# A change to a kernel

A Trainium2 kernel in Tile. Each change is traced through the code before it is run; then its result is given, and at the end why.

## The inputs

From the reference program:

~~~python
D_MODEL = 1024
BATCH = 1
SEQ = 2048
DEPTH = 1
CHUNK = 64
Q_BLOCK = 128
EPS = 1e-6
D_MIX = D_MODEL
M_HEADS = 4
M_WIDTH = D_MIX // 2
M_HEAD_DIM = M_WIDTH // M_HEADS
CONV_WIDTH = 4
A_HEADS = 4
A_WIDTH = D_MIX - M_WIDTH
A_HEAD_DIM = A_WIDTH // A_HEADS
A_QK_DIM = A_HEAD_DIM // 2
IN_SIZES = (2 * M_WIDTH, M_WIDTH, M_WIDTH, M_HEADS, M_HEADS, A_WIDTH, A_WIDTH, A_WIDTH)
IN_COLS = sum(IN_SIZES)
IN_SPLITS = tuple(int(s) for s in np.cumsum(IN_SIZES)[:-1])
N_GROUPS = 4
EXPERTS_PER_GROUP = 8
N_EXPERTS = N_GROUPS * EXPERTS_PER_GROUP
TOP_K = 2
D_EXPERT = D_MODEL // 2
MOE_BLOCK = 256
kernel_name = 'hymba_mlstm_diffattn_hmoe_block'
_drawn_inputs = setup_inputs
def setup_inputs(seed: int = 0) -> dict:
    key = jax.random.key(seed)
    ks = jax.random.split(key, 24)
    nrm = jax.random.normal
    f32 = jnp.float32
    L = DEPTH
    gain = lambda k, n: 1.0 + 0.01 * nrm(k, (L, n), f32)
    return {
        'x': nrm(ks[0], (BATCH, SEQ, D_MODEL), f32),
        'norm1_w': gain(ks[1], D_MODEL),
        'w_in': nrm(ks[2], (L, D_MODEL, IN_COLS), f32) * D_MODEL ** -0.5,
        'b_igate': 0.1 * nrm(ks[3], (L, M_HEADS), f32),
        'b_fgate': jnp.linspace(3.0, 6.0, M_HEADS, dtype=f32)[None, :] + 0.1 * nrm(ks[4], (L, M_HEADS), f32),
        'conv_w': nrm(ks[5], (L, CONV_WIDTH, 2 * M_WIDTH), f32) * CONV_WIDTH ** -0.5,
        'conv_b': 0.01 * nrm(ks[6], (L, 2 * M_WIDTH), f32),
        'm_norm_w': gain(ks[7], M_HEAD_DIM),
        'q_norm_w': gain(ks[8], A_QK_DIM),
        'k_norm_w': gain(ks[9], A_QK_DIM),
        'lambda_q1': 0.1 * nrm(ks[10], (L, A_QK_DIM), f32),
        'lambda_k1': 0.1 * nrm(ks[11], (L, A_QK_DIM), f32),
        'lambda_q2': 0.1 * nrm(ks[12], (L, A_QK_DIM), f32),
        'lambda_k2': 0.1 * nrm(ks[13], (L, A_QK_DIM), f32),
        'a_norm_w': gain(ks[14], A_HEAD_DIM),
        'w_out': nrm(ks[15], (L, D_MIX, D_MODEL), f32) * D_MIX ** -0.5,
        'norm2_w': gain(ks[16], D_MODEL),
        'w_group': nrm(ks[17], (L, D_MODEL, N_GROUPS), f32) * D_MODEL ** -0.5,
        'b_group': 0.01 * nrm(ks[18], (L, N_GROUPS), f32),
        'w_expert': nrm(ks[19], (L, D_MODEL, N_EXPERTS), f32) * D_MODEL ** -0.5,
        'b_expert': 0.01 * nrm(ks[20], (L, N_EXPERTS), f32),
        'w_gate': nrm(ks[21], (L, N_EXPERTS, D_MODEL, D_EXPERT), f32) * D_MODEL ** -0.5,
        'w_up': nrm(ks[22], (L, N_EXPERTS, D_MODEL, D_EXPERT), f32) * D_MODEL ** -0.5,
        'w_down': nrm(ks[23], (L, N_EXPERTS, D_EXPERT, D_MODEL), f32) * D_EXPERT ** -0.5,
    }
def setup_inputs(seed=0):
    import zlib
    import numpy as np
    out = dict(_drawn_inputs(seed))
    spreads = {}
    factors = {'b_igate': 64.0,
     'conv_b': 4.506,
     'm_norm_w': 3.869,
     'q_norm_w': 5.106,
     'k_norm_w': 4.231,
     'lambda_q1': 5.857,
     'a_norm_w': 4.498,
     'norm2_w': 3.208,
     'b_group': 5.835,
     'b_expert': 4.807}
    for name, (base, spread) in spreads.items():
        noise = np.random.default_rng([zlib.crc32(name.encode()), seed]).standard_normal(out[name].shape)
        drawn = base * np.exp(spread * noise) if base else spread * noise
        out[name] = __import__('jax').numpy.asarray(drawn.astype(out[name].dtype))
    for name, factor in factors.items():
        out[name] = (out[name] * factor).astype(out[name].dtype)
    return out
~~~

## The kernel

This version passes the check below. Parts that the changes do not touch are left out, as marked.

~~~python
import math
import concourse.bass as bass
import concourse.tile as tile
from concourse import mybir
from concourse.bass import ds
F32 = mybir.dt.float32
F32R = mybir.dt.float32r
BF16 = mybir.dt.bfloat16
I32 = mybir.dt.int32
U32 = mybir.dt.uint32
AF = mybir.ActivationFunctionType
OP = mybir.AluOpType
AX = mybir.AxisListType
PSUM = bass.MemoryType.PSUM
DRAM = bass.MemoryType.DRAM
S, D = 2048, 1024
P = 128
NB = S // P
DC = D // P
H = 4
HD = 128
NE = 32
NG = 4
EPG = 8
DE = 512
EPS = 1e-6
LAMBDA_INIT = 0.8 - 0.6 * math.exp(-0.3 * 0)
C_MV, C_MO, C_MI, C_MF, C_AQ, C_AK, C_AV = 1024, 1536, 2048, 2052, 2056, 2568, 3080
IN_COLS = 3592
WA = 1544
SLOTS = 2048
OROWS = S + P
RING = 16
RAWS = 4
NEG = -1e30
def block_kernel(tc, a, out):
    nc = tc.nc
    V, A, G, T = nc.vector, nc.scalar, nc.gpsimd, nc.tensor
    def split_h(dst, src, scale=1.0):
        A.activation(dst, src, AF.Copy, scale=scale)
    def split_l(dst, src, h, scale=None):
        if scale is None:
            V.tensor_tensor(dst, src, h.bitcast(F32), OP.subtract)
        else:
            V.scalar_tensor_tensor(dst, src, scale, h.bitcast(F32), op0=OP.mult, op1=OP.subtract)
    def rsqrt(pool, src, scale, bias, nm):
        n = src.shape[1]
        z = pool.tile([P, n], F32, name=nm + "z", tag=nm + "z")
        V.tensor_scalar(z, src, scale, bias, op0=OP.mult, op1=OP.add)
        y = pool.tile([P, n], F32, name=nm + "y", tag=nm + "y")
        V.tensor_scalar(y.bitcast(I32), z.bitcast(I32), -0.5, float(0x5F3759DF), op0=OP.mult, op1=OP.add)
        V.tensor_scalar(z, z, -0.5, None, op0=OP.mult)
        t = pool.tile([P, n], F32, name=nm + "t", tag=nm + "t")
# ... lines 54 to 61 left out
        return y
    def mm3(ps, xh, xl, wh, wl, start, stop):
        T.matmul(ps, xh, wh, start=start, stop=False)
        T.matmul(ps, xh, wl, start=False, stop=False)
        T.matmul(ps, xl, wh, start=False, stop=stop)
    def bcast(ap, n):
        return bass.AP(tensor=ap.tensor, offset=ap.offset, ap=[[0, P], [1, n]])
    def cols(ap, n):
        return bass.AP(tensor=ap.tensor, offset=ap.offset, ap=[[1, P], [P, n]])
    x, w_in = a["x"][0], a["w_in"][0]
    with tc.tile_pool(name="const", bufs=1) as cp, tc.tile_pool(name="dram", bufs=1, space=DRAM) as dp:
        hT_d = dp.tile([NB, P, 2, DC, P], F32, name="hT_d")
        q_d = dp.tile([H, 4, 2, 2, 64, 512], F32, name="q_d")
        k_d = dp.tile([H, 4, 2, 2, 64, 512], F32, name="k_d")
        v_d = dp.tile([S, 512], F32, name="v_d")
        cat_d = dp.tile([S, D], F32, name="cat_d")
        h2_d = dp.tile([S, D], F32, name="h2_d")
        tb_d = dp.tile([NE * SLOTS, 4], F32, name="tb_d")
        jp = cp.tile([P, P], I32, name="jp")
        G.iota(jp, pattern=[[1, P]], base=0, channel_multiplier=-1)
        ident = cp.tile([P, P], F32, name="ident")
        V.tensor_scalar(ident, jp, 0.0, None, op0=OP.is_equal)
        identb = cp.tile([P, P], BF16, name="identb")
        V.tensor_copy(identb, ident)
        before = cp.tile([P, P], BF16, name="before")
        V.tensor_scalar(before, jp, 0.0, None, op0=OP.is_gt)
        cmask = cp.tile([P, P], BF16, name="cmask")
        V.tensor_scalar(cmask, jp, 0.0, NEG, op0=OP.is_lt, op1=OP.mult)
        onesb = cp.tile([P, P], BF16, name="onesb")
        V.memset(onesb, 1.0)
        qm = cp.tile([1, P], BF16, name="qm")
        V.memset(qm, 0.0)
        V.memset(qm[:, 0:64], NEG)
        km = cp.tile([1, P], BF16, name="km")
        V.memset(km, 0.0)
        V.memset(km[:, 64:128], 1.0)
        ones64 = cp.tile([64, P], F32, name="ones64")
        V.memset(ones64, 1.0)
        n1c = cp.tile([P, DC], F32, name="n1c")
        nc.sync.dma_start(n1c, cols(a["norm1_w"], DC))
        qw = cp.tile([P, 2], F32, name="qw")
# ... lines 103 to 105 left out
        nw = cp.tile([P, 2], F32, name="nw")
        for j, nm in enumerate(("m_norm_w", "a_norm_w")):
            nc.sync.dma_start(nw[:, j:j + 1], a[nm].rearrange("l d -> d l"))
        V.tensor_scalar(nw[:, 1:2], nw[:, 1:2], 1.0 - LAMBDA_INIT, None, op0=OP.mult)
        gb = cp.tile([P, 2, H], F32, name="gb")
        nc.sync.dma_start(gb[:, 0, :], bcast(a["b_igate"], H))
        nc.sync.dma_start(gb[:, 1, :], bcast(a["b_fgate"], H))
        cw = cp.tile([P, 4, 2 * H], F32, name="cw")
        for j in range(4):
            nc.sync.dma_start(cw[:, j, :], a["conv_w"][0, j].rearrange("(c p) -> p c", p=P))
        cb = cp.tile([P, 2 * H], F32, name="cb")
        nc.sync.dma_start(cb, cols(a["conv_b"], 2 * H))
        lam4 = cp.tile([P, 4, 64], F32, name="lam4")
        for j, nm in enumerate(("lambda_q1", "lambda_k1", "lambda_q2", "lambda_k2")):
            nc.sync.dma_start(lam4[:, j, :], bcast(a[nm], 64))
        lprod = cp.tile([P, 2, 64], F32, name="lprod")
        V.tensor_tensor(lprod, lam4[:, 0:4:2, :], lam4[:, 1:4:2, :], OP.mult)
        lsum = cp.tile([P, 2], F32, name="lsum")
        V.tensor_reduce(lsum, lprod, axis=AX.X, op=OP.add)
        A.activation(lsum, lsum, AF.Exp)
        neglam = cp.tile([P, 1], F32, name="neglam")
        V.scalar_tensor_tensor(neglam, lsum[:, 1:2], -LAMBDA_INIT, lsum[:, 0:1], op0=OP.add, op1=OP.subtract)
        gcol = cp.tile([P, 2, H, NB], F32, name="gcol")
        with tc.tile_pool(name="fill", bufs=1) as fp:
            ft = fp.tile([P, P, 4], F32, name="ft")
# ... lines 131 to 136 left out
            zt = fp.tile([P, D], F32, name="zt")
            V.memset(zt, 0.0)
            G.dma_start(out[S:OROWS, :], zt)
        with tc.tile_pool(name="wa", bufs=1) as wap, tc.tile_pool(name="sa", bufs=2) as sp, \
                tc.tile_pool(name="pa", bufs=1, space=PSUM) as pp:
            wh = wap.tile([P, DC, WA], F32R, name="wh")
            wl = wap.tile([P, DC, WA], F32R, name="wl")
            pieces = [(0, C_AQ, 512), (512, C_AK, 512), (1024, C_AV, 256), (1280, C_MI, 4),
                      (1284, C_AV + 256, 256), (1540, C_MF, 4)]
            for dst, src, n in pieces:
                for d in range(0, DC, 2):
                    if n > 4:
                        st = sp.tile([P, 2, n], F32, name="wst", tag="wst", bufs=3)
                        nc.sync.dma_start(st, w_in[d * P:(d + 2) * P, src:src + n].rearrange("(c p) n -> p c n", p=P))
                        split_h(wh[:, d:d + 2, dst:dst + n], st)
                        split_l(wl[:, d:d + 2, dst:dst + n], st, wh[:, d:d + 2, dst:dst + n])
                if n == 4:
                    st = sp.tile([P, DC, n], F32, name="wst", tag="wst", bufs=3)
                    nc.sync.dma_start(st, w_in[:, src:src + n].rearrange("(c p) n -> p c n", p=P))
                    split_h(wh[:, :, dst:dst + n], st)
                    split_l(wl[:, :, dst:dst + n], st, wh[:, :, dst:dst + n])
            qkT = None
            for i in range(NB):
                b = i % 4
                xt = sp.tile([P, D], F32, name="xt")
                nc.sync.dma_start(xt, x[i * P:(i + 1) * P, :])
                sq = sp.tile([P, D], F32, name="sq", bufs=1)
                ss = sp.tile([P, 1], F32, name="ss")
                A.activation(sq, xt, AF.Square, accum_out=ss)
                V.tensor_scalar(xt, xt, rsqrt(sp, ss, 1.0 / D, EPS, "rx"), None, op0=OP.mult)
                ht = sp.tile([P, 2, DC, P], F32R, name="ht")
                for hf in range(2):
                    pt = pp.tile([P, 4, P], F32, name="pt", bufs=2)
# ... lines 170 to 176 left out
                def proj(c0, n, nm):
                    ps = pp.tile([P, 512], F32, name=nm)
                    for d in range(DC):
                        mm3(ps[:, :n], ht[:, 0, d, :], ht[:, 1, d, :], wh[:, d, c0:c0 + n], wl[:, d, c0:c0 + n],
                            d == 0, d == DC - 1)
                    return ps
                if b == 0:
                    qkT = [[sp.tile([P, H, 512], F32R, name=f"qkT{j}{hl}", bufs=1) for hl in range(2)] for j in range(2)]
                sq2 = sp.tile([P, 2, 512], F32, name="sq2", bufs=1)
                s2 = sp.tile([P, 16], F32, name="s2")
                qn = sp.tile([P, 2, 512], F32, name="qn")
                for j in range(2):
                    ps = proj(j * 512, 512, "pq" if j == 0 else "pk")
                    A.activation(sq2[:, j, :], ps, AF.Square)
                    V.tensor_reduce(s2[:, j * 8:j * 8 + 8], sq2[:, j, :].rearrange("p (g d) -> p g d", d=64),
# ... lines 192 to 196 left out
                vt = sp.tile([P, 512], F32, name="vt")
# ... lines 198 to 202 left out
                for j in range(2):
                    pt = pp.tile([P, 4, P], F32, name="pt2", bufs=2)
# ... lines 205 to 214 left out
        HC = H * NB
        vrow = cp.tile([HC, P], F32, name="vrow")
        ucol = cp.tile([P, HC], F32, name="ucol")
        ecol = cp.tile([P, HC], F32, name="ecol")
        icol = cp.tile([P, HC], F32, name="icol")
        dcol = cp.tile([P, HC], F32, name="dcol")
        with tc.tile_pool(name="gt", bufs=1) as gp, tc.tile_pool(name="pg", bufs=2, space=PSUM) as pp:
            gi = gp.tile([HC, P], F32, name="gi")
            gf = gp.tile([HC, P], F32, name="gf")
            for j, t in enumerate((gi, gf)):
                pt = pp.tile([HC, P], F32, name="pt")
                T.transpose(pt, gcol[:, j].rearrange("p h c -> p (h c)"), ident)
                V.tensor_copy(t, pt)
            t1 = gp.tile([HC, P], F32, name="t1")
            A.activation(t1, gf, AF.Abs)
            A.activation(t1, t1, AF.Exp, scale=-1.0)
            A.activation(t1, t1, AF.Ln, bias=1.0)
            lf = gp.tile([HC, P], F32, name="lf")
            V.scalar_tensor_tensor(lf, gf, 0.0, t1, op0=OP.min, op1=OP.subtract)
            zr = gp.tile([HC, P], F32, name="zr")
            V.memset(zr, 0.0)
            bc = gp.tile([HC, P], F32, name="bc")
            V.tensor_tensor_scan(bc, lf, zr, 0.0, OP.add, OP.add)
            gm = gp.tile([HC, P], F32, name="gm")
            V.tensor_tensor_scan(gm, lf, gi, NEG, OP.add, OP.max)
            ends = gp.tile([HC, 2], F32, name="ends")
            V.tensor_copy(ends[:, 0:1], bc[:, P - 1:P])
            V.tensor_copy(ends[:, 1:2], gm[:, P - 1:P])
            er = gp.tile([1, 2, HC], F32, name="er")
            for j in range(2):
                pt = pp.tile([1, HC], F32, name="pt1", tag="pt")
                T.transpose(pt, ends[:, j:j + 1], ident[:HC, :HC])
                V.tensor_copy(er[:, j, :], pt)
            mr = gp.tile([1, H, NB + 1], F32, name="mr")
# ... lines 249 to 252 left out
            mp = gp.tile([1, HC], F32, name="mp")
            V.tensor_copy(mp.rearrange("p (h c) -> p h c", h=H), mr[:, :, :NB])
            pt = pp.tile([HC, 1], F32, name="pt2", tag="pt")
            T.matmul(pt, mp, ones64[:1, :1], start=True, stop=True)
            mprev = gp.tile([HC, 1], F32, name="mprev")
            V.tensor_copy(mprev, pt)
            mt = gp.tile([HC, P], F32, name="mt")
            V.scalar_tensor_tensor(mt, bc, mprev, gm, op0=OP.add, op1=OP.max)
            V.tensor_tensor(vrow, bc, mt, OP.subtract)
            ur = gp.tile([HC, P], F32, name="ur")
            V.tensor_tensor(ur, gi, bc, OP.subtract)
            ir = gp.tile([HC, P], F32, name="ir")
            A.activation(ir, vrow, AF.Exp, bias=mprev)
            em = gp.tile([HC, P], F32, name="em")
            V.tensor_scalar(em, mt, -1.0, math.log(4.0 * math.sqrt(128.0)), op0=OP.mult, op1=OP.add)
            A.activation(em, em, AF.Exp)
            for src, dst in ((ur, ucol), (em, ecol), (ir, icol)):
                pt = pp.tile([P, HC], F32, name="pt3", tag="pt")
                T.transpose(pt, src, ident[:HC, :HC])
                V.tensor_copy(dst, pt)
            dg = gp.tile([HC, HC], F32, name="dg")
            V.tensor_scalar(dg, ident[:HC, :HC], ir[:, P - 1:P], None, op0=OP.mult)
            pt = pp.tile([P, HC], F32, name="pt4", tag="pt")
            T.matmul(pt, ones64, dg, start=True, stop=True)
            V.tensor_copy(dcol, pt)
        with tc.tile_pool(name="wr", bufs=1) as wp, tc.tile_pool(name="rr", bufs=2) as sp, \
                tc.tile_pool(name="pr", bufs=1, space=PSUM) as pp:
            for r in range(H):
                wh = wp.tile([P, DC, 4, P], F32R, name="wrh")
                wl = wp.tile([P, DC, 4, P], F32R, name="wrl")
                for j, c0 in enumerate((0, 512, C_MV, C_MO)):
                    for d in range(0, DC, 4):
                        st = sp.tile([P, 4, P], F32, name="wst2")
                        nc.sync.dma_start(st, w_in[d * P:(d + 4) * P, c0 + r * P:c0 + (r + 1) * P]
                                          .rearrange("(c p) n -> p c n", p=P))
                        split_h(wh[:, d:d + 4, j, :], st)
                        split_l(wl[:, d:d + 4, j, :], st, wh[:, d:d + 4, j, :])
                Cst = sp.tile([P, HD + 1], F32, name="Cst")
                V.memset(Cst, 0.0)
                KS, VS = [], []
                raw_prev = [None, None]
                for sb in range(NB // 4):
                    hss, qts = [], []
                    for u in range(2):
                        hs = sp.tile([P, 2, 2, DC, P], F32R, name="hs", bufs=3)
# ... lines 298 to 300 left out
                    kt = sp.tile([P, 2, 512], F32R, name="kt", bufs=5)
                    for u in range(2):
                        qts.append(sp.tile([P, 2, 2, 256], F32R, name="qt"))
# ... lines 304 to 309 left out
                    va = sp.tile([P, 4, HD], F32, name="va", bufs=5)
# ... lines 311 to 314 left out
                    for j in range(2):
                        ps = pp.tile([P, 512], F32, name="proj")
                        for u in range(2):
                            pu = ps[:, u * 256:(u + 1) * 256]
                            for d in range(DC):
                                m0, m1 = hss[u][:, :, 0, d, :], hss[u][:, :, 1, d, :]
                                T.matmul(pu, wh[:, d, j, :], m0, start=d == 0, stop=False)
                                T.matmul(pu, wh[:, d, j, :], m1, start=False, stop=False)
                                T.matmul(pu, wl[:, d, j, :], m0, start=False, stop=d == DC - 1)
                        c = j * H + r
                        raw = sp.tile([P, 3 + 512], F32, name=f"raw{j}")
                        if sb == 0:
                            V.memset(raw[:, 0:3], 0.0)
                        else:
                            V.tensor_copy(raw[:, 0:3], raw_prev[j][:, 512:515])
                        A.activation(raw[:, 3:], ps, AF.Copy)
                        raw_prev[j] = raw
                        t = sp.tile([P, 512], F32, name=f"cv{j}", bufs=1)
# ... lines 333 to 335 left out
                        th = sp.tile([P, 512], F32, name="th", bufs=1)
                        A.activation(th, t, AF.Tanh, scale=0.5)
                        sl = sp.tile([P, 512], F32, name=f"sil{j}")
                        V.scalar_tensor_tensor(sl, th, 1.0, t, op0=OP.add, op1=OP.mult)
                        sil.append(sl)
                    mst = sp.tile([P, 4, HD], F32, name="mst")
                    ast = sp.tile([P, 4, HD], F32, name="ast")
                    num = sp.tile([P, 4, HD + 1], F32, name="num")
                    tho = sp.tile([P, 4, HD], F32, name="tho")
                    nrm = sp.tile([P, 8], F32, name="nrm")
                    for b in range(4):
# ... lines 347 to 350 left out
                        mx = sp.tile([P, 2, 4], F32, name="mx")
                        nm = sp.tile([P, 2], F32, name="nm")
                        rs = sp.tile([P, 2, 4], F32, name="rs")
                        rt = sp.tile([P, 2], F32, name="rt")
                        rv = sp.tile([P, 2], F32, name="rv")
                        for m in range(2):
                            pr = sp.tile([P, S], F32, name="prob", bufs=3)
                            pm.append(pr)
                            sc = []
                            for c in range(nch):
                                n = 512 if c < sb else (b + 1) * P
                                ps = pp.tile([P, 512], F32, name="sc", bufs=4)
                                for o in range(2):
                                    T.matmul(ps[:, :n], qts[b // 2][:, o, m, b % 2 * P:(b % 2 + 1) * P], KS[c][:, m, :n],
                                             start=o == 0, stop=o == 1 and c < sb)
                                if c == sb:
                                    T.matmul(ps[:, n - P:n], qm, km, start=False, stop=True)
                                V.reduce_max(mx[:, m, c:c + 1], ps[:, :n], axis=AX.X)
                                sc.append((ps, n))
                            src = mx[:, m, 0:1]
                            if nch > 1:
                                V.reduce_max(nm[:, m:m + 1], mx[:, m, :nch], axis=AX.X)
                                src = nm[:, m:m + 1]
                            V.tensor_scalar(nm[:, m:m + 1], src, -0.125, None, op0=OP.mult)
                            for c, (ps, n) in enumerate(sc):
                                A.activation(pr[:, c * 512:c * 512 + n], ps[:, :n], AF.Exp, bias=nm[:, m:m + 1],
# ... lines 377 to 379 left out
                        cc = sp.tile([P, 1], F32, name="cc")
                        V.scalar_tensor_tensor(cc, rt[:, 0:1], neglam, rv[:, 1:2], op0=OP.mult, op1=OP.mult)
                        ps = pp.tile([P, 512], F32, name="proj")
                        for d in range(DC):
                            mm3(ps[:, :256], hss[b // 2][:, b % 2, 0, d, :], hss[b // 2][:, b % 2, 1, d, :], wh[:, d, 2:4, :], wl[:, d, 2:4, :],
                                d == 0, d == DC - 1)
                        v1 = sp.tile([P, HD + 1], F32, name="v1")
# ... lines 387 to 390 left out
                        pd = pp.tile([P, 512], F32, name="ml", bufs=2)
                        T.matmul(pd[:, :P], ident[:HC, hc:hc + 1].to_broadcast([HC, P]), vrow, start=True, stop=False)
                        T.matmul(pd[:, :P], identb, cmask, start=False, stop=True)
                        dT = sp.tile([P, P], F32, name="dT")
                        A.activation(dT, pd[:, :P], AF.Exp, bias=ucol[:, hc:hc + 1])
                        pk = pp.tile([P, 512], F32, name="ml", bufs=2)
                        T.transpose(pk[:, :P], kT, ident)
                        kw = sp.tile([P, HD], F32, name="kw")
                        A.activation(kw, pk[:, :P], AF.Copy, scale=dT[:, P - 1:P])
                        pS = pp.tile([P, 512], F32, name="ml", bufs=2)
                        T.matmul(pS[:, :P], kT, qT, start=True, stop=True)
                        sT = sp.tile([P, P], F32, name="sT")
                        V.tensor_tensor(sT, pS[:, :P], dT, OP.mult)
                        pB = pp.tile([P, 512], F32, name="ml", bufs=2)
                        T.matmul(pB[:, :HD + 1], qT, Cst, start=True, stop=True)
                        bq = sp.tile([P, HD + 1], F32, name="bq")
                        A.activation(bq, pB[:, :HD + 1], AF.Copy, scale=icol[:, hc:hc + 1])
                        pA = pp.tile([P, 512], F32, name="ml", bufs=2)
                        T.matmul(pA[:, :HD + 1], sT, v1, start=True, stop=True)
                        V.tensor_tensor(num[:, b, :], pA[:, :HD + 1], bq, OP.add)
                        pC = pp.tile([P, 512], F32, name="ml", bufs=2)
                        T.matmul(pC[:, :HD + 1], kw, v1, start=True, stop=True)
                        Cn = sp.tile([P, HD + 1], F32, name="Cst")
                        V.scalar_tensor_tensor(Cn, Cst, dcol[:, hc:hc + 1], pC[:, :HD + 1], op0=OP.mult, op1=OP.add)
                        Cst = Cn
                        po = pp.tile([P, 512], F32, name="pv")
                        for c in range(nch):
                            n = 512 if c < sb else (b + 1) * P
                            s0 = slice(c * 512, c * 512 + n)
                            V.scalar_tensor_tensor(pm[0][:, s0], pm[1][:, s0], cc, pm[0][:, s0], op0=OP.mult, op1=OP.add)
                            pt = pp.tile([P, 512], F32, name="sc", bufs=4)
                            for kb in range(n // P):
                                T.transpose(pt[:, kb * P:(kb + 1) * P], pm[0][:, c * 512 + kb * P:c * 512 + (kb + 1) * P], ident)
                            aT = sp.tile([P, 512], F32, name="aT")
                            if c % 2 == 0:
                                A.activation(aT[:, :n], pt[:, :n], AF.Copy)
                            else:
                                V.tensor_copy(aT[:, :n], pt[:, :n])
                            for kb in range(n // P):
# ... lines 430 to 432 left out
                        sqa = sp.tile([P, HD], F32, name="sqa", bufs=1)
# ... lines 434 to 436 left out
                    dd = sp.tile([P, 4], F32, name="dd")
# ... lines 438 to 442 left out
                    for b in range(4):
                        sqa = sp.tile([P, HD], F32, name="sqa", bufs=1)
                        A.activation(sqa, mst[:, b, :], AF.Square, scale=0.5, accum_out=nrm[:, 4 + b:5 + b])
                    ry = rsqrt(sp, nrm, 1.0 / HD, EPS, "rn")
                    V.tensor_scalar(ry[:, 4:8], ry[:, 4:8], 0.5, None, op0=OP.mult)
                    for j, st in enumerate((ast, mst)):
                        G.tensor_tensor(st, st, ry[:, 4 * j:4 * j + 4].unsqueeze(2).to_broadcast([P, 4, HD]), OP.mult)
                    for st, c0 in ((mst, r * P), (ast, 512 + r * P)):
                        G.dma_start(cat_d[sb * 512:(sb + 1) * 512, c0:c0 + P].rearrange("(b p) e -> p b e", p=P), st)
        cnt = cp.tile([P, NE], F32, name="cnt")
        V.memset(cnt, 0.0)
        cnti = cp.tile([1, NE + 1], I32, name="cnti")
        with tc.tile_pool(name="w2", bufs=1) as wp, tc.tile_pool(name="oo", bufs=2) as sp, \
                tc.tile_pool(name="po", bufs=1, space=PSUM) as pp:
            n2b = sp.tile([P, D], F32, name="n2b", bufs=1)
            nc.sync.dma_start(n2b, bcast(a["norm2_w"], D))
            wr = sp.tile([P, DC, NG + NE], F32, name="wr", bufs=1)
            nc.sync.dma_start(wr[:, :, :NG], a["w_group"][0].rearrange("(c p) n -> p c n", p=P))
            nc.sync.dma_start(wr[:, :, NG:], a["w_expert"][0].rearrange("(c p) n -> p c n", p=P))
            rb = sp.tile([P, NG + NE], F32, name="rb", bufs=1)
            nc.sync.dma_start(rb[:, :NG], bcast(a["b_group"], NG))
            nc.sync.dma_start(rb[:, NG:], bcast(a["b_expert"], NE))
            io8 = sp.tile([P, EPG], F32, name="io8", bufs=1)
            G.iota(io8, pattern=[[1, EPG]], base=0, channel_multiplier=0, allow_small_or_imprecise_dtypes=True)
            io32 = sp.tile([P, NE], F32, name="io32", bufs=1)
            G.iota(io32, pattern=[[1, NE]], base=0, channel_multiplier=0, allow_small_or_imprecise_dtypes=True)
            ebase = sp.tile([P, NE], F32, name="ebase", bufs=1)
            G.iota(ebase, pattern=[[SLOTS, NE]], base=0, channel_multiplier=0, allow_small_or_imprecise_dtypes=True)
            woh = wp.tile([P, DC, D], F32R, name="woh")
            wol = wp.tile([P, DC, D], F32R, name="wol")
            for d in range(DC):
                st = sp.tile([P, D], F32, name="wst3")
# ... lines 475 to 477 left out
            def project(i):
                rows = slice(i * P, (i + 1) * P)
                ct = sp.tile([P, D], F32, name="ct")
                nc.sync.dma_start(ct, cat_d[rows, :])
                xt = sp.tile([P, D], F32, name="xt")
                nc.sync.dma_start(xt, x[rows, :])
                ch = sp.tile([P, 2, DC, P], F32R, name="ch")
                for hf in range(2):
                    pt = pp.tile([P, 4, P], F32, name="pt", bufs=2)
# ... lines 487 to 490 left out
                x2 = sp.tile([P, D], F32, name="x2")
                for n in range(2):
                    ps = pp.tile([P, 512], F32, name="pj", bufs=2)
# ... lines 494 to 497 left out
                G.dma_start(out[rows, :], x2)
                return x2
            def route(i, x2):
                rows = slice(i * P, (i + 1) * P)
                sq = sp.tile([P, D], F32, name="sq", bufs=1)
                ss = sp.tile([P, 1], F32, name="ss")
                A.activation(sq, x2, AF.Square, accum_out=ss)
                ry = rsqrt(sp, ss, 1.0 / D, EPS, "r2")
                h2 = sp.tile([P, D], F32, name="h2")
                V.scalar_tensor_tensor(h2, x2, ry, n2b, op0=OP.mult, op1=OP.mult)
                G.dma_start(h2_d[rows, :], h2)
                hT = sp.tile([P, DC, P], F32, name="hT")
                for hf in range(2):
                    pt = pp.tile([P, 4, P], F32, name="pt2", bufs=2)
                    for j in range(4):
                        T.transpose(pt[:, j, :], h2[:, (hf * 4 + j) * P:(hf * 4 + j + 1) * P], ident)
                    A.activation(hT[:, hf * 4:hf * 4 + 4, :], pt, AF.Copy)
                ps = pp.tile([P, NG + NE], F32, name="pl")
                for d in range(DC):
                    T.matmul(ps, hT[:, d, :], wr[:, d, :], start=d == 0, stop=d == DC - 1)
                lg = sp.tile([P, 8 + NE], F32, name="lg")
                V.memset(lg[:, NG:8], -3e38)
                V.tensor_tensor(lg[:, 0:NG], ps[:, 0:NG], rb[:, 0:NG], OP.add)
                V.tensor_tensor(lg[:, 8:], ps[:, NG:], rb[:, NG:], OP.add)
                mg = sp.tile([P, 8], F32, name="mg")
                V.max(mg, lg[:, 0:8])
                xg = sp.tile([P, 8], U32, name="xg")
                V.max_index(xg, mg, lg[:, 0:8])
                sel = sp.tile([P, 4], F32, name="sel")
                V.tensor_copy(sel[:, 0:1], xg[:, 0:1])
                og = sp.tile([P, NG], F32, name="og")
                V.tensor_scalar(og, io8[:, :NG], sel[:, 0:1], None, op0=OP.is_equal)
                em = sp.tile([P, NG, EPG], F32, name="em")
                V.tensor_tensor(em, lg[:, 8:].rearrange("p (g e) -> p g e", g=NG),
                                og.unsqueeze(2).to_broadcast([P, NG, EPG]), OP.mult)
                el = sp.tile([P, EPG], F32, name="el")
                V.tensor_reduce(el, em.rearrange("p g e -> p e g"), axis=AX.X, op=OP.add)
                me = sp.tile([P, 8], F32, name="me")
                V.max(me, el)
                xe = sp.tile([P, 8], U32, name="xe")
                V.max_index(xe, me, el)
                wg = sp.tile([P, 8], F32, name="wg")
                V.tensor_scalar(wg[:, 0:1], mg[:, 0:1], -1.0, None, op0=OP.mult)
                eg = sp.tile([P, NG], F32, name="eg")
                A.activation(eg, lg[:, 0:NG], AF.Exp, bias=wg[:, 0:1], accum_out=wg[:, 1:2])
                V.tensor_scalar(wg[:, 2:3], me[:, 0:1], -1.0, None, op0=OP.mult)
                A.activation(wg[:, 3:4], me[:, 1:2], AF.Exp, bias=wg[:, 2:3])
                V.tensor_scalar(wg[:, 4:5], wg[:, 3:4], 1.0, wg[:, 1:2], op0=OP.add, op1=OP.mult)
                V.reciprocal(wg[:, 5:6], wg[:, 4:5])
                V.tensor_scalar(wg[:, 6:7], wg[:, 5:6], 0.5, None, op0=OP.mult)
                V.tensor_scalar(wg[:, 7:8], wg[:, 6:7], wg[:, 3:4], None, op0=OP.mult)
                V.tensor_copy(sel[:, 1:3], xe[:, 0:2])
                eid = sp.tile([P, 2], F32, name="eid")
                V.tensor_scalar(eid[:, 0:1], sel[:, 0:1], float(EPG), sel[:, 1:2], op0=OP.mult, op1=OP.add)
                V.tensor_scalar(eid[:, 1:2], sel[:, 0:1], float(EPG), sel[:, 2:3], op0=OP.mult, op1=OP.add)
                oh = sp.tile([P, 2, NE], F32, name="oh")
                for j in range(2):
                    V.tensor_scalar(oh[:, j, :], io32, eid[:, j:j + 1], None, op0=OP.is_equal)
                ohb = sp.tile([P, NE], BF16, name="ohb")
                V.tensor_tensor(ohb, oh[:, 0, :], oh[:, 1, :], OP.add)
                pr = pp.tile([P, 2, NE], F32, name="prk")
                T.matmul(pr[:, 0, :], before, ohb, start=True, stop=True)
                T.matmul(pr[:, 1, :], onesb, ohb, start=True, stop=True)
                base = sp.tile([P, NE], F32, name="base")
                V.tensor_tensor(base, cnt, ebase, OP.add)
                V.tensor_tensor(base, pr[:, 0, :], base, OP.add)
                V.tensor_tensor(cnt, pr[:, 1, :], cnt, OP.add)
                pos = sp.tile([P, 2], F32, name="pos")
                scr = sp.tile([P, NE], F32, name="scr")
                posi = sp.tile([P, 2], I32, name="posi")
# ... lines 568 to 571 left out
                for j in range(2):
                    en = sp.tile([P, 4], F32, name=f"en{j}")
# ... lines 574 to 577 left out
                    G.indirect_dma_start(out=tb_d, out_offset=bass.IndirectOffsetOnAxis(ap=posi[:, j:j + 1], axis=0),
                                         in_=en, in_offset=None)
            prev = None
            for i in range(NB):
                x2 = project(i)
                if prev is not None:
                    route(i - 1, prev)
                prev = x2
            route(NB - 1, prev)
            mc = sp.tile([1, 1], F32, name="mc")
# ... lines 588 to 590 left out
        with tc.tile_pool(name="mw", bufs=1) as wp, tc.tile_pool(name="mo", bufs=2) as sp, \
                tc.tile_pool(name="pm", bufs=1, space=PSUM) as pp:
            def fetch(row0, nm):
                ix = sp.tile([P, 4], F32, name=f"ix{nm}", tag=f"ix{nm}")
                nc.sync.dma_start(ix, tb_d[row0:row0 + P, :] if isinstance(row0, int) else tb_d[ds(row0, P), :])
                xg = sp.tile([P, D], F32, name=f"xg{nm}", tag=f"xg{nm}")
                G.memset(xg, 0.0)
                G.indirect_dma_start(out=xg, out_offset=None, in_=h2_d,
                                     in_offset=bass.IndirectOffsetOnAxis(ap=ix[:, 0:1].bitcast(I32), axis=0),
                                     bounds_check=S - 1, oob_is_err=False)
                return ix, xg
            def sources(g, u, w):
                r = [t[d * P:(d + 4) * P, c * 256:(c + 1) * 256].rearrange("(c p) n -> p c n", p=P)
                     for c in range(2) for d in (0, 4) for t in (g, u)]
                return r + [w[f * P:(f + 1) * P, :].rearrange("p (c n) -> p c n", c=4) for f in range(4)]
            raws = [wp.tile([P, 4, 256], F32, name=f"wraw{j}") for j in range(RAWS)]
            his = [wp.tile([P, 4, 256], F32R, name=f"whi{j}") for j in range(RING)]
            los = [wp.tile([P, 4, 256], F32R, name=f"wlo{j}") for j in range(RING)]
            def load(j, src):
                nc.sync.dma_start(raws[j % RAWS], src)
            def split(j):
                split_h(his[j % RING], raws[j % RAWS])
                split_l(los[j % RING], raws[j % RAWS], his[j % RING])
            def pieces(j):
                return [(his[k % RING], los[k % RING]) for k in range(j, j + 12)]
            def new_xT():
                return sp.tile([P, 2, DC, P], F32R, name="xT")
            def turn(xT, xg):
                for hf in range(2):
                    pt = pp.tile([P, 4, P], F32, name="pt", bufs=2)
                    for j in range(4):
                        T.transpose(pt[:, j, :], xg[:, (hf * 4 + j) * P:(hf * 4 + j + 1) * P], ident)
                    split_h(xT[:, 0, hf * 4:hf * 4 + 4, :], pt)
                    split_l(xT[:, 1, hf * 4:hf * 4 + 4, :], pt, xT[:, 0, hf * 4:hf * 4 + 4, :])
            def ffn1(xT, w, hT, c):
                pg = pp.tile([P, 256], F32, name="pg", bufs=2)
                pu = pp.tile([P, 256], F32, name="pu", bufs=2)
                for d in range(DC):
                    gh, gl = w[4 * c + d // 4 * 2]
                    uh, ul = w[4 * c + d // 4 * 2 + 1]
                    s, e, j = d == 0, d == DC - 1, d % 4
                    T.matmul(pg, xT[:, 0, d, :], gh[:, j, :], start=s, stop=False)
                    T.matmul(pg, xT[:, 0, d, :], gl[:, j, :], start=False, stop=False)
                    T.matmul(pu, xT[:, 0, d, :], uh[:, j, :], start=s, stop=False)
                    T.matmul(pu, xT[:, 0, d, :], ul[:, j, :], start=False, stop=False)
                    T.matmul(pg, xT[:, 1, d, :], gh[:, j, :], start=False, stop=e)
                    T.matmul(pu, xT[:, 1, d, :], uh[:, j, :], start=False, stop=e)
                th = sp.tile([P, 256], F32, name="th")
                A.activation(th, pg, AF.Tanh, scale=0.5)
                V.scalar_tensor_tensor(th, th, 1.0, pg, op0=OP.add, op1=OP.mult)
                V.tensor_tensor(th, pu, th, OP.mult)
                pt = pp.tile([P, 4, P], F32, name="pt", bufs=2)
                for j in range(2):
                    T.transpose(pt[:, j, :], th[:, j * P:(j + 1) * P], ident)
                split_h(hT[:, 0, c * 2:c * 2 + 2, :], pt[:, 0:2, :])
                split_l(hT[:, 1, c * 2:c * 2 + 2, :], pt[:, 0:2, :], hT[:, 0, c * 2:c * 2 + 2, :])
            def ffn2(ix, w, hT):
                y = sp.tile([P, D], F32, name="y")
                py = [pp.tile([P, 512], F32, name=f"py{n}") for n in range(2)]
                for f in range(4):
                    wh, wl = w[8 + f]
                    s, e = f == 0, f == 3
                    for n in range(2):
                        T.matmul(py[n], hT[:, 0, f, :], wh[:, 2 * n:2 * n + 2, :], start=s, stop=False)
                        T.matmul(py[n], hT[:, 0, f, :], wl[:, 2 * n:2 * n + 2, :], start=False, stop=False)
                    for n in range(2):
                        T.matmul(py[n], hT[:, 1, f, :], wh[:, 2 * n:2 * n + 2, :], start=False, stop=e)
                for n in range(2):
                    A.activation(y[:, n * 512:(n + 1) * 512], py[n], AF.Copy, scale=ix[:, 1:2])
                G.indirect_dma_start(out=out, out_offset=bass.IndirectOffsetOnAxis(ap=ix[:, 2:3].bitcast(I32), axis=0),
                                     in_=y, in_offset=None, compute_op=OP.add)
            def new_hT():
                return sp.tile([P, 2, 4, P], F32R, name="hT")
# ... lines 664 to 666 left out
            for e in range(NE):
                srcs += sources(wg_d[e], wu_d[e], wd_d[e])
            def ready(j0, j1):
                for j in range(j0, min(j1, len(srcs))):
                    split(j)
                    if j + RAWS < len(srcs):
                        load(j + RAWS, srcs[j + RAWS])
            for j in range(RAWS):
                load(j, srcs[j])
            ix0, xg0 = fetch(0, "0")
            xT = new_xT()
            turn(xT, xg0)
            ready(0, 12)
            for e in range(NE):
                w = pieces(12 * e)
                ix1, xg1 = fetch(e * SLOTS + P, "1")
                nxt = fetch((e + 1) * SLOTS, "0") if e + 1 < NE else None
                hT = new_hT()
                ffn1(xT, w, hT, 0)
                ffn1(xT, w, hT, 1)
                ready(12 * e + 12, 12 * e + RING)
                xTn = new_xT() if nxt else None
                n = nc.values_load(cnti[:1, e:e + 1], min_val=0, max_val=S, skip_runtime_bounds_check_because=why)
                with tc.If(n > P) as cond:
                    xT1, hT1 = xT, new_hT()
                    turn(xT1, xg1)
                    ffn2(ix0, w, hT)
                    ffn1(xT1, w, hT1, 0)
                    ffn1(xT1, w, hT1, 1)
                    if nxt:
                        turn(xTn, nxt[1])
                    ready(12 * e + RING, 12 * e + 20)
                    ffn2(ix1, w, hT1)
                    ready(12 * e + 20, 12 * e + 24)
                with cond.Else():
                    if nxt:
                        turn(xTn, nxt[1])
                    ffn2(ix0, w, hT)
                    ready(12 * e + RING, 12 * e + 24)
                if nxt:
                    ix0, xg0 = nxt
                    xT = xTn
            n = nc.values_load(cnti[:1, NE:NE + 1], min_val=0, max_val=S, skip_runtime_bounds_check_because=why)
            with tc.If(n > 2 * P):
                with tc.For_i(0, NE, 1) as e:
                    ne = nc.values_load(cnti[:1, ds(e, 1)], min_val=0, max_val=S, skip_runtime_bounds_check_because=why)
                    with tc.If(ne > 2 * P):
                        with tc.For_i(2 * P, ne, P) as s0:
                            ix, xg = fetch(e * SLOTS + s0, "0")
                            for j, t in enumerate(sources(*(a[k][0, ds(e, 1)].rearrange("o k n -> (o k) n")
                                                            for k in ("w_gate", "w_up", "w_down")))):
# ... lines 718 to 720 left out
                            xT, hT = new_xT(), new_hT()
                            turn(xT, xg)
                            ffn1(xT, w, hT, 0)
                            ffn1(xT, w, hT, 1)
                            ffn2(ix, w, hT)
_INS = ["x", "norm1_w", "w_in", "b_igate", "b_fgate", "conv_w", "conv_b", "m_norm_w", "q_norm_w", "k_norm_w",
        "lambda_q1", "lambda_k1", "lambda_q2", "lambda_k2", "a_norm_w", "w_out", "norm2_w", "w_group", "b_group",
        "w_expert", "b_expert", "w_gate", "w_up", "w_down"]
def kernel(**inputs):
    import numpy as np
    import concourse.bacc as bacc
    from concourse.bass_utils import run_bass_kernel_spmd
    nc = bacc.Bacc("TRN2", target_bir_lowering=False, num_devices=1)
    arrays, aps = {}, {}
    for name in _INS:
        arr = np.ascontiguousarray(inputs[name])
        arrays[name] = arr
        aps[name] = nc.dram_tensor(name, arr.shape, mybir.dt.from_np(arr.dtype), kind="ExternalInput").ap()
    out = nc.dram_tensor("out", (OROWS, D), F32, kind="ExternalOutput").ap()
    with tile.TileContext(nc) as tc:
        block_kernel(tc, aps, out)
    r = run_bass_kernel_spmd(nc, [arrays], core_ids=[0])
    return r.results[0]["out"][:S].reshape(1, S, D)
~~~

## The check

Each version is built for the chip and then run in the instruction-level simulator with its race detector on. The run must end, and the outputs must be finite and agree with the reference within bounds. A version can fail by a data race, a semaphore race, a deadlock, NaN or inf, wrong values, a read of memory that it has not written, or a refusal by the build. The simulator fills memory that was never written with NaN and refuses most reads of bytes that still belong to an earlier tile. Tile gives a tile its slot at its first write; tiles of one tag take their slots in the order in which the code first writes them, while other ready work may be reordered; a deadlock over slots is found when the kernel is built.

## Change 1, to the kernel above

~~~diff
--- before.py
+++ after.py
@@ -622,7 +622,7 @@
                         T.transpose(pt[:, j, :], xg[:, (hf * 4 + j) * P:(hf * 4 + j + 1) * P], ident)
                     split_h(xT[:, 0, hf * 4:hf * 4 + 4, :], pt)
                     split_l(xT[:, 1, hf * 4:hf * 4 + 4, :], pt, xT[:, 0, hf * 4:hf * 4 + 4, :])
-            def ffn1(xT, w, hT, c):
+            def ffn1(xT, w, c):
                 pg = pp.tile([P, 256], F32, name="pg", bufs=2)
                 pu = pp.tile([P, 256], F32, name="pu", bufs=2)
                 for d in range(DC):
@@ -639,22 +639,25 @@
                 A.activation(th, pg, AF.Tanh, scale=0.5)
                 V.scalar_tensor_tensor(th, th, 1.0, pg, op0=OP.add, op1=OP.mult)
                 V.tensor_tensor(th, pu, th, OP.mult)
+                return th
+            def turn_h(th, hT, c):
                 pt = pp.tile([P, 4, P], F32, name="pt", bufs=2)
                 for j in range(2):
                     T.transpose(pt[:, j, :], th[:, j * P:(j + 1) * P], ident)
                 split_h(hT[:, 0, c * 2:c * 2 + 2, :], pt[:, 0:2, :])
                 split_l(hT[:, 1, c * 2:c * 2 + 2, :], pt[:, 0:2, :], hT[:, 0, c * 2:c * 2 + 2, :])
-            def ffn2(ix, w, hT):
+            def new_py():
+                return [pp.tile([P, 512], F32, name=f"py{n}") for n in range(2)]
+            def ffn2(py, w, hT, f):
+                wh, wl = w[8 + f]
+                s, e = f == 0, f == 3
+                for n in range(2):
+                    T.matmul(py[n], hT[:, 0, f, :], wh[:, 2 * n:2 * n + 2, :], start=s, stop=False)
+                    T.matmul(py[n], hT[:, 0, f, :], wl[:, 2 * n:2 * n + 2, :], start=False, stop=False)
+                for n in range(2):
+                    T.matmul(py[n], hT[:, 1, f, :], wh[:, 2 * n:2 * n + 2, :], start=False, stop=e)
+            def emit(py, ix):
                 y = sp.tile([P, D], F32, name="y")
-                py = [pp.tile([P, 512], F32, name=f"py{n}") for n in range(2)]
-                for f in range(4):
-                    wh, wl = w[8 + f]
-                    s, e = f == 0, f == 3
-                    for n in range(2):
-                        T.matmul(py[n], hT[:, 0, f, :], wh[:, 2 * n:2 * n + 2, :], start=s, stop=False)
-                        T.matmul(py[n], hT[:, 0, f, :], wl[:, 2 * n:2 * n + 2, :], start=False, stop=False)
-                    for n in range(2):
-                        T.matmul(py[n], hT[:, 1, f, :], wh[:, 2 * n:2 * n + 2, :], start=False, stop=e)
                 for n in range(2):
                     A.activation(y[:, n * 512:(n + 1) * 512], py[n], AF.Copy, scale=ix[:, 1:2])
                 G.indirect_dma_start(out=out, out_offset=bass.IndirectOffsetOnAxis(ap=ix[:, 2:3].bitcast(I32), axis=0),
@@ -681,27 +684,39 @@
                 w = pieces(12 * e)
                 ix1, xg1 = fetch(e * SLOTS + P, "1")
                 nxt = fetch((e + 1) * SLOTS, "0") if e + 1 < NE else None
-                hT = new_hT()
-                ffn1(xT, w, hT, 0)
-                ffn1(xT, w, hT, 1)
+                hT, py = new_hT(), new_py()
+                xTn = new_xT() if nxt else None
+                t0 = ffn1(xT, w, 0)
+                turn_h(t0, hT, 0)
+                t1 = ffn1(xT, w, 1)
+                if nxt:
+                    turn(xTn, nxt[1])
+                ffn2(py, w, hT, 0)
+                turn_h(t1, hT, 1)
+                ffn2(py, w, hT, 1)
                 ready(12 * e + 12, 12 * e + RING)
-                xTn = new_xT() if nxt else None
                 n = nc.values_load(cnti[:1, e:e + 1], min_val=0, max_val=S, skip_runtime_bounds_check_because=why)
                 with tc.If(n > P) as cond:
                     xT1, hT1 = xT, new_hT()
                     turn(xT1, xg1)
-                    ffn2(ix0, w, hT)
-                    ffn1(xT1, w, hT1, 0)
-                    ffn1(xT1, w, hT1, 1)
-                    if nxt:
-                        turn(xTn, nxt[1])
+                    ffn2(py, w, hT, 2)
+                    ffn2(py, w, hT, 3)
+                    emit(py, ix0)
+                    py1 = new_py()
+                    t0 = ffn1(xT1, w, 0)
+                    turn_h(t0, hT1, 0)
+                    t1 = ffn1(xT1, w, 1)
                     ready(12 * e + RING, 12 * e + 20)
-                    ffn2(ix1, w, hT1)
+                    ffn2(py1, w, hT1, 0)
+                    turn_h(t1, hT1, 1)
+                    for f in range(1, 4):
+                        ffn2(py1, w, hT1, f)
                     ready(12 * e + 20, 12 * e + 24)
+                    emit(py1, ix1)
                 with cond.Else():
-                    if nxt:
-                        turn(xTn, nxt[1])
-                    ffn2(ix0, w, hT)
+                    ffn2(py, w, hT, 2)
+                    ffn2(py, w, hT, 3)
+                    emit(py, ix0)
                     ready(12 * e + RING, 12 * e + 24)
                 if nxt:
                     ix0, xg0 = nxt
@@ -718,11 +733,13 @@
                                 load(j, t)
                                 split(j)
                             w = pieces(0)
-                            xT, hT = new_xT(), new_hT()
+                            xT, hT, py = new_xT(), new_hT(), new_py()
                             turn(xT, xg)
-                            ffn1(xT, w, hT, 0)
-                            ffn1(xT, w, hT, 1)
-                            ffn2(ix, w, hT)
+                            for c in range(2):
+                                turn_h(ffn1(xT, w, c), hT, c)
+                            for f in range(4):
+                                ffn2(py, w, hT, f)
+                            emit(py, ix)
 _INS = ["x", "norm1_w", "w_in", "b_igate", "b_fgate", "conv_w", "conv_b", "m_norm_w", "q_norm_w", "k_norm_w",
         "lambda_q1", "lambda_k1", "lambda_q2", "lambda_k2", "a_norm_w", "w_out", "norm2_w", "w_group", "b_group",
         "w_expert", "b_expert", "w_gate", "w_up", "w_down"]
~~~

### Trace

1. The diff, hunk by hunk.
- Hunk 1: `ffn1` loses its `hT` argument; no buffer changes.
- Hunk 2: `ffn1` returns `th` (SBUF tag `th`, pool `mo`, bufs=2); the transposes and splits move to `turn_h` (PSUM tag `pt`, bufs=2); `py0`, `py1` (PSUM, bufs=1) come from `new_py`; `ffn2` does one `f`; `emit` holds `y`, the evacuation and the scatter into `out`.
- Hunk 3: `hT`, `py`, `xTn` are made before `tc.If`; `turn(xTn, nxt[1])` and `ffn2` for f = 0, 1 move before the `If`; f = 2, 3 and `emit` go into both arms; in the `If` arm `py1 = new_py()` is made and the `ready` calls change neighbours.
- Hunk 4: the overflow loop is rewritten with the new helpers.

2. PSUM space. Pool `pm`: `pt` 2 banks, `pg` 2 (1 KiB padded to a bank), `pu` 2, `py0` 1, `py1` 1, total 8 of 8. The change adds no tag, so the count stays at 8, and each `py[n]` has exactly one slot.

3. `th` slots. `t0` takes slot A and is read by `turn_h(t0, hT, 0)`; `t1` takes slot B and is read by `turn_h(t1, hT, 1)` before the `If`. Both die outside the block. In the arm, the new `t0`, `t1` repeat this. At most two are live against bufs=2.

4. `pt` slots. Each `pt` is written by transposes and read at once by `split_h` and `split_l`. Before the `If` the order is `turn_h(t0)`, two in `turn(xTn)`, `turn_h(t1)`. None waits on a later tile.

5. Who writes `hT[:, :, f, :]` before `ffn2` reads it? `turn_h(t0, hT, 0)` writes columns 0:2, `turn_h(t1, hT, 1)` writes 2:4. Outside: f = 0 follows `turn_h(t0)`; f = 1 needs only 0:2; f = 2, 3 run in the arms, after `turn_h(t1)`. For `hT1`: f = 0 after `turn_h(t0, hT1, 0)`, f = 1..3 after `turn_h(t1, hT1, 1)`. Every read has its writer.

6. Does the accumulation survive the interleaving? `s, e = f == 0, f == 3` gives `start=True` once for each `py[n]`. Between f = 0 and f = 3 run transposes into `pt`. The Trainium skill, "PSUM — Partial Sum Buffer", states that a `first_mm` clears the written-bits only of the bank holding its output. `pt`, `pg`, `pu` are live in other banks than `py`, so the bits of `py` stay set, also across the branch.

7. The weight ring, RING = 16. For e = 0, `w` is pieces 0..11 in slots 0..11; `ready(12, 16)` writes slots 12..15, which are free. In the `If` arm `ready(16, 20)` writes slots 0..3, last read by `ffn1(xT1, w, 0)`, which precedes it. `ready(20, 24)` writes slots 4..7, read by `ffn1(xT1, w, 1)`, also earlier. `ffn2` reads `w[8..11]`, slots 8..11, untouched until `ready(24, 28)` in trip 1, after every `ffn2` of expert 0. For e = 1, `w` is slots 12..15, 0..7; `ready(24, 28)` writes 8..11; `ready(28, 36)` writes 12..15, 0..3, the gate and up pieces; the down pieces are in 4..7. For e = 31, `min(j1, len(srcs))` with 384 sources empties all the ranges from 384 on. The ring is sound.

8. `xT` slots, bufs=2. At e = 0, `xT` holds slot A and `xTn` takes B at `turn(xTn, nxt[1])`. `xT1, hT1 = xT, new_hT()` reuses A; its last read is in the arm of trip 0. At e = 1 the new `xTn` needs A, released once the block of trip 0 ends. `turn(xT1, xg1)` overwrites A after both outside `ffn1` calls, a write-after-read on one tile that Tile tracks. `xTn` is now first written outside the conditional, which removes a first write inside the arms.

9. `ix0`, `xg0`, `y`, `hT`. `ix0` of expert e and of e + 1 fill the two slots of tag `ix0`; `emit(py, ix0)` reads the older in both arms. Tag `hT` has the outer `hT` and the inner `hT1`, two of two. `y` is made twice in the `If` arm, two of two. The `If` arm scatters with `ix0` then `ix1` as before; a token appears once per expert, so the rows differ.

10. `py` slots across the conditional. `py = new_py()` is now made before `tc.If` and first written by `ffn2(py, w, hT, 0)` outside it, so each `py[n]` holds the only slot of its tag on entry. Its accessors are the outside matmuls, `ffn2(py, w, hT, 2)`, `ffn2(py, w, hT, 3)` and `emit(py, ix0)` in the `If` arm, and the same three calls in the `Else` arm. A tile's release depends on all its accessors, and an `If`/`Else` block is scheduled as one unit, with nothing outside interleaved. Can the slot come free before `py1` needs it? `py1 = new_py()` names its tiles `py0` and `py1` again, same tags, bufs=1, and `ffn2(py1, w, hT1, 0)` writes them first inside the `If` arm. That write needs the slot of the outer `py`.

11. Following it through at e = 0. The outer `py` belongs to the enclosing scope, and its last accessors in traced order are in the `Else` arm, behind the whole `If` arm. Its release therefore follows the conditional. The conditional cannot finish until `ffn2(py1, w, hT1, 0)` has a slot. The matmul waits for the release, the release waits for the block, the block waits for the matmul. The passing code avoided this: each `ffn2` call made its own `py` inside the arm, used it up there, and freed it for the next call. For `hT`, which crosses the boundary in the same way, the second slot serves `hT1`; `py` has no second slot, and step 2 leaves no bank for one. Both arms are scheduled at build time, so the counts in `cnti` do not matter. How Tile places a release for a tile read in both arms is not stated beyond its dependence on all accessors; a release placed per arm would remove the cycle.

12. The overflow loop. `xT`, `hT`, `py` are all made, written and read in one body; `turn_h` for c = 0, 1 precedes `ffn2` for f = 0..3. None of these three crosses a block boundary here.

13. Operands. No instruction changes engine, dtype or shape: `py[n]` is 512 fp32, one bank; `V.tensor_tensor(th, pu, th, OP.mult)` has one PSUM input. Lines 664 to 666 (`srcs`, `why`) are left out.

14. Weighing. Data flow, ring indices and accumulation flags close in steps 3 to 9. The one fault is the single `py` slot, held from outside the `If` through the `Else` arm and demanded again by `py1` inside the `If` arm. It does not depend on data or schedule and is met at e = 0 while the kernel is built, before any simulation. The forecast is a deadlock over slots found by the build; a refusal worded as a builder check is the second reading, and a pass needs a release inside the arm.

Verdict before the run: it deadlocks (chance of passing: 25 in 100).

### Result

The version deadlocked.

~~~text
DeadlockException: Deadlock detected!
Tile py0_18046 (needed by I-18173, InstMatmult from kernel.py::655) is waiting for a slot of tag 'py0' (without tag= or offset=, a tile's tag is its name) of pool 'pm' (bufs=1); all of that tag's slots are held by py0_17846.
Tile py1_18047 (needed by I-18175, InstMatmult from kernel.py::655) is waiting for a slot of tag 'py1' (without tag= or offset=, a tile's tag is its name) of pool 'pm' (bufs=1); all of that tag's slots are held by py1_17847.
If the tiles on a line above must be live at the same time, raise bufs= for their tag or give some of them another tag.
  line 757, in kernel: with tile.TileContext(nc) as tc:
~~~

## Trying a fix

Steps 10 and 11 found this. `py0_17846` and `py1_17847` are the outer `py`; `py0_18046` and `py1_18047` are `py1`, with bufs=1. With 8 of 8 banks used, the repair must reuse the outer tiles after `emit(py, ix0)`, as `xT1` reuses `xT`.

~~~diff
--- before.py
+++ after.py
@@ -703,5 +703,5 @@
                     ffn2(py, w, hT, 3)
                     emit(py, ix0)
-                    py1 = new_py()
+                    py1 = py
                     t0 = ffn1(xT1, w, 0)
                     turn_h(t0, hT1, 0)
~~~

No second allocation of `py0` or `py1` remains inside the arm, and the banks stay at 8. The matmul of f = 0 with `start=True` follows the reads in `emit(py, ix0)` on the same tiles, an order Tile tracks, and it starts a fresh sum. `hT` with `hT1`, and `xT` with `xTn`, fit their two slots. The remaining risk is a second slot cycle or a race that the build error hid; it looks small. Chance of passing: 88 in 100.

The patched version passed the check.

The run confirms that the reused outer tiles remove the slot cycle and that the outputs agree; it was not run on a chip. The patch cures the fault and gives up no part of the change: with one slot per tag, `py1` had to follow `emit(py, ix0)` anyway. "must reuse" is too strong: `bufs=1` for `pg` and for `pu` would free the two banks that `bufs=2` for `py0` and `py1` needs, and each `pg` and `pu` is made and used up within one `ffn1` call; that version was not run. The overflow loop needs no mending.

## Why change 1 failed

The deciding rule, from the message: tiles of one tag that are live together need a slot each. The outer `py` is still used in both arms, and the message shows that it still held the only slot of each tag when `py1` needed one in the `If` arm. That its first write in front of the `tc.If`, with its use in the arms, is what held the slot past `emit(py, ix0)` is inferred from the code. Before the change, each `ffn2` call made and finished its own `py` within one arm, so one slot served them in turn.

On a chip. The build stops while the instructions are being ordered, so no program exists and nothing reaches a chip.

The trace in hindsight. The forecast was right, by the real cause; steps 10 and 11 decided it and hold. Step 11 left open where Tile places the release of a tile used in both arms; the result settles that it did not come before `ffn2(py1, w, hT1, 0)`, though the message does not say where it sits. It also settles that the build reports a deadlock rather than a refusal. The 384 sources of step 7 rest on `srcs` starting empty, likely in the left-out lines. The failing version never reached the simulator; the patched version did and passed, which agrees with steps 3 to 9 as a whole but tests none of them alone.

To carry over. When a tile's first write moves in front of a `tc.If` while the arms still use it, check whether an arm makes another tile of the same tag. The outer tile can keep its slot into the arm, so give the tag a second slot or the inner tile another tag, in PSUM with a free bank for the second slot or for a new tag, or let the arm reuse the outer tile once its last read in that arm is traced.
